# A change to a kernel

A Trainium2 kernel in raw Bass. Each change is traced through the code before it is run; then its result is given, and at the end why.

## The inputs

From the reference program:

~~~python
D_MODEL = 1024
BATCH = 1
SEQ = 128
DEPTH = 2
DEC_BATCH = 1
DEC_SEQ = 256
PAST_LEN = 128
GRID_W = 64
EPS = 1e-6
NEG_INF = -1e30
CONV_W = 5
CHUNK = 64
SSD_HEADS = 4
SSD_HEAD_DIM = 64
SSD_WIDTH = SSD_HEADS * SSD_HEAD_DIM
SSD_GROUPS = 2
SSD_STATE = 64
SSD_CONV_CH = SSD_WIDTH + 2 * SSD_GROUPS * SSD_STATE
SSD_COLS = SSD_WIDTH + SSD_CONV_CH + 2 * SSD_HEADS
GDN_HEADS = 4
GDN_HEAD_DIM = 64
GDN_WIDTH = GDN_HEADS * GDN_HEAD_DIM
GDN_COLS = 4 * GDN_WIDTH + 4 * GDN_HEADS
FNET_GROUPS = 4
FNET_GROUP_DIM = 64
FNET_WIDTH = FNET_GROUPS * FNET_GROUP_DIM
FNET_COLS = FNET_WIDTH
ATT_HEADS = 4
ATT_KV_HEADS = 2
ATT_REP = ATT_HEADS // ATT_KV_HEADS
ATT_HEAD_DIM = 64
ATT_WIDTH = ATT_HEADS * ATT_HEAD_DIM
ATT_COLS = ATT_WIDTH + 2 * ATT_KV_HEADS * ATT_HEAD_DIM
WINDOW = 128
ABLOCK = 128
ROPE_THETA = 10000.0
MIX_WIDTH = SSD_WIDTH + GDN_WIDTH + FNET_WIDTH + ATT_WIDTH
IN_COLS = SSD_COLS + GDN_COLS + FNET_COLS + ATT_COLS
PEER_HEADS = 8
PEER_NKEYS = 128
~~~

The reference program's inputs, by name, type and shape:

~~~text
x_prompt: float32 [1, 128, 1024]
x_sample: float32 [1, 256, 1024]
cache_k: float32 [1, 2, 128, 2, 64]
cache_v: float32 [1, 2, 128, 2, 64]
state_ssd: float32 [1, 2, 2, 4, 64, 64]
state_gdn: float32 [1, 2, 2, 4, 64, 64]
c: float32 [1, 1024]
c_ctx: float32 [1024]
w_mod: float32 [2, 1024, 6144]
b_mod: float32 [2, 6144]
norm1_w: float32 [2, 1024]
norm2_w: float32 [2, 1024]
w_in: float32 [2, 1024, 2584]
w_out: float32 [2, 1024, 1024]
ssd_conv_w: float32 [2, 5, 512]
ssd_conv_b: float32 [2, 512]
ssd_A_log: float32 [2, 2, 4]
ssd_dt_bias: float32 [2, 2, 4]
ssd_D: float32 [2, 4]
ssd_norm_w: float32 [2, 256]
gdn_conv_w: float32 [2, 5, 768]
gdn_conv_b: float32 [2, 768]
gdn_A_log: float32 [2, 2, 4]
gdn_dt_bias: float32 [2, 2, 4]
gdn_norm_w: float32 [2, 64]
q_norm_w: float32 [2, 64]
k_norm_w: float32 [2, 64]
att_sink: float32 [2, 4]
peer_w_q: float32 [2, 1024, 2048]
peer_keys: float32 [2, 8, 2, 128, 128]
peer_u: float32 [2, 16384, 1024]
peer_v: float32 [2, 16384, 1024]
~~~

## The kernel

This version passes the check below. Parts that the changes do not touch are left out, as marked.

~~~python
from contextlib import ExitStack
import numpy as np
import concourse.bass as bass
from concourse import mybir
F32 = mybir.dt.float32
U32 = mybir.dt.uint32
ALU = mybir.AluOpType
ACT = mybir.ActivationFunctionType
AX_X = mybir.AxisListType.X
P = 128
D = 1024
DC = D // P
DEPTH = 2
# ... lines 14 to 19 left out
LEVELS = 7
# ... lines 21 to 27 left out
GROUP_TILES = [[0], [1, 2]]
UNITS = [(0, 0), (1, 0), (0, 1), (1, 1)]
HB = 4
# ... lines 31 to 36 stand in the diff
LANES = P // GROUPS
WCOLS = 4
WCOL_WIDTH = STEP * LANES + LANES
WB = 256
WRING = 2
def seq_tiles(u):
    first = [0, 1, 3, 4][u]
    return [(first + i, t) for i, t in enumerate(GROUP_TILES[UNITS[u][0]])]
def constants():
    i = np.arange(P)
# ... lines 47 to 52 stand in the diff
    for flip in (0, 1):
        for l in range(LEVELS):
            same = (i[:, None] >> (l + 1)) == (i[None, :] >> (l + 1))
            m = same & (((i[:, None] >> l) & 1) == 0) & (((i[None, :] >> l) & 1) == 1)
            lv.append(m.T if flip else m)
# ... lines 58 to 64 left out
    parts["chan"] = chan.reshape(P, -1)
    for name, L in (("dftP", 128), ("dftS", 256)):
        k = np.arange(L)
        a = 2 * np.pi * (np.outer(k, k) % L) / L
        cs = np.stack([np.cos(a), -np.sin(a)], 0) / np.sqrt(L * HD)
        parts[name] = cs.reshape(2, L // P, P, L).transpose(2, 1, 0, 3).reshape(P, -1)
# ... lines 71 to 73 left out
    parts["blk"] = blk
# ... lines 75 to 78 left out
    rope = np.stack([np.cos(ang), np.sin(ang)], 1)
    parts["rope"] = rope.reshape(2, P, 2, 32).transpose(1, 0, 2, 3).reshape(P, -1)
    dist = np.abs(np.arange(256)[:, None] - np.arange(256)[None, :])
    wm = np.where(dist <= 128, 0, NEG)
# ... lines 83 to 89 stand in the diff
        at += a.shape[1]
    return np.concatenate([a.astype(np.float32) for a in parts.values()], 1), where, levels
FRONT = [("conv", 4), ("conv", 5), ("tok", 0), ("conv", 6), ("conv", 7), ("tok", 1), ("conv", 0), ("conv", 1), ("l2", 0), ("tok", 2),
         ("conv", 2), ("conv", 3), ("conv", 8), ("conv", 9), ("tok", 3), ("turn", 0), ("fnet", 10), ("fnet", 11), ("turn", 1)]
CONV_ORDER = [j for kind, j in FRONT if kind == "conv"]
CONV_BEFORE = {j: CONV_ORDER[n - 2] for n, j in enumerate(CONV_ORDER) if n >= 2}
SAMPLE_WEAVE = {
    "norm1": ([2], 2), "proj": ([1, 1, 0, 1, 1, 1, 1, 0, 1, 1, 0, 1, 1, 1, 0, 1, 0, 1, 0], 1),
    "intra0": ([1, 1, 0, 1, 1, 1, 1, 1, 1, 0], 0), "intra1": ([1, 1, 0, 1, 1, 1, 0, 1, 0, 0], 1),
    "scan": ([0, 0, 1, 0, 1, 0, 1, 0], 1), "fnet": ([], 1), "attp": ([1], 1), "att0": ([0, 1, 1], 0), "att1": ([0, 1, 1], 0),
    "query": ([3] + [0, 1, 1, 1] * 4, 1), "topk0": ([3], 0), "topk1": ([1], 0)}
PROMPT_WEAVE = {
    "norm1": ([2], 3), "proj": ([3] * 19, 2), "intra0": ([1, 1, 2, 2, 2, 2, 2, 2, 2, 2], 2), "scan": ([0, 0, 0, 0, 0, 0, 3], 4),
    "fnet": ([], 2), "attp": ([1], 2), "att0": ([1, 1, 1], 1), "out": ([0] + [1] * 6, 0),
    "query": ([2] + [0, 1] * 8, 0), "topk0": ([12], 0)}
def mix_points(u):
    g, nt = UNITS[u][0], len(GROUP_TILES[UNITS[u][0]])
    if u:
        weave = SAMPLE_WEAVE if g else PROMPT_WEAVE
# ... lines 109 to 115 stand in the diff
                pts.append(((stage, k), within[k] if k < len(within) else 0))
            pts.append((stage, end))
        return pts
    pts = []
    def add(stage, inner, w, end=0):
# ... lines 121 to 126 stand in the diff
    pts.append(("proj", 5))
    add("intra0", [0, 1, 2, 3, 4, 5, 6, 7, 8, 9], 5, 3)
    add("scan", [6, 7], 5, 5)
    add("fnet", [], 1, 5)
    add("attp", [0], 4, 5)
    add("att0", range(3), 4, 3)
    add("out", range(8), 2 * nt, 2)
    add("query", range(17), 2 * nt, 4)
    add("topk0", [0], 2, 4)
    return pts
def stages_of(u):
    return [k for k, _ in mix_points(u) if isinstance(k, str)]
def schedule():
    main = [("const",), ("layer", 0)]
# ... lines 141 to 147 stand in the diff
            for q, t in seq_tiles(u - 1):
                own += [("u", q, t, i, i + 1, (h,)) for i in range(STEPS) for h in range(2)]
            for q, t in seq_tiles(u - 1):
                own += [("gelu", q, t)] + [("v", q, t, i, i + 1, (h,)) for i in range(STEPS) for h in range(2)] + [("end", u - 1, q, t)]
        pts = mix_points(u)
        if u == 0:
# ... lines 154 to 165 stand in the diff
            upto[u, k] = len(side) + n
        side += own
# ... lines 168 to 176 stand in the diff
        main.append(("u", q, t, 0, STEPS, (0, 1)))
    for q, t in seq_tiles(3):
        main += [("gelu", q, t), ("v", q, t, 0, STEPS, (0, 1)), ("end", 3, q, t)]
    main.append(("final",))
    return main, side, upto
SHARED = {
    "setup_full": ["x_full_", "mod_full", "modacc_full"],
# ... lines 184 to 191 left out
    "setup_copied": ["c_silu", "x_copied_", "x_out_copied", "modrow_copied"],
# ... lines 193 to 198 left out
    "act_tail": ["squares", "rms_read", "h_ready", "h2_copied", "q_copied", "s_copied", "gate_exp", "gelu_done", "wT_copied"],
    "dve_setup": ["init", "mod_copied", "modA_ready"],
# ... lines 201 to 209 left out
def build(nc, a, outs, seen):
    noted, counts = {}, {}
    _, CW, _ = constants()
# ... lines 213 to 218 left out
    with ExitStack() as ctx:
        def sb(name, shape, dt=F32):
            return ctx.enter_context(nc.sbuf_tensor("sb_" + name, shape, dt))
# ... lines 222 to 226 left out
        def tick(name, key=0, by=1):
            s = SEMAPHORE_OF.get(name, name)
            counts[s] = counts.get(s, 0) + by
            noted[name, key] = counts[s]
            return sem(s), by
        def done(name, key=0):
            return sem(SEMAPHORE_OF.get(name, name)), seen[name, key] if seen else 1
# ... lines 234 to 239 left out
        cst = sb("cst", [P, sum(w for _, w in CW.values())])
        def con(name, i=0, n=None):
            o, w = CW[name]
            n = w if n is None else n
            return cst[:, o + i * n:o + i * n + n]
        lvl = sb("lvl", [P, 2, LEVELS, P], mybir.dt.uint8)
        ident, ones, blk = con("ident"), con("ones"), con("blk")
        xT = sb("xT", [P, DC, 3 * P])
        hT = sb("hT", [P, DC, 2 * P])
        wring = sb("wring", [P, WRING, DC, WB])
# ... lines 250 to 254 left out
        modT = sb("modT", [P, DEPTH, 48, 2])
        modA = sb("modA", [P, DEPTH, 2, DC, 2])
        colT = sb("colT", [P, DEPTH, 64])
        keysT = sb("keysT", [P, 16, P])
        h2 = sb("h2", [P, 2, D])
# ... lines 260 to 265 left out
        gatew = sb("gatew", [P, 3, SLOTS])
        dots = sb("dots", [P, 3, SLOTS])
# ... lines 268 to 274 stand in the diff
        zs = sb("zs", [P, 2, 2, 256])
        qkv = sb("qkv", [P, 2, 512])
# ... lines 277 to 285 left out
        ycat = dec[:, :, :, :].rearrange("p a b c -> p a (b c)")
# ... lines 287 to 296 left out
        hst = sb("hst", [P, 2, P])
        sgd = sb("sgd", [P, 2, 2, HD])
# ... lines 299 to 304 stand in the diff
        i16f = ke[:, :, :].rearrange("p i (a b) -> p (i a) b", b=16).rearrange("p (k r) b -> p k r b", k=4)
        topk = tok[:, :, :].rearrange("p a b -> p (a b)")
# ... lines 307 to 314 left out
        pb = ctx.enter_context(nc.psum_tensor("pb", [P, 6, 512], F32))
        pv = ctx.enter_context(nc.psum_tensor("pv", [P, 2, 512], F32))
# ... lines 317 to 323 left out
        def bc2(ap, n):
            return ap.unsqueeze(len(ap.shape)).to_broadcast(tuple(ap.shape) + (n,))
        def dims(u):
            g, l = UNITS[u]
            nt = len(GROUP_TILES[g])
            return g, l, nt, nt * P, g * P
# ... lines 330 to 350 left out
        def h2_of(t):
            return h2[:, max(t - 1, 0), :]
        def engine_schedule(items, stages):
            ran = [0]
            def gap(u, *point):
                point = point[0] if len(point) == 1 else point
                while ran[0] < upto[u, point]:
                    it = side[ran[0]]
                    ran[0] += 1
                    items.get(it[0], lambda *x: None)(*it[1:])
            def run():
                for it in sched:
                    if it[0] == "mix":
                        stages.get(it[1], lambda u: None)(it[2])
                        gap(it[2], it[1])
                    elif it[0] == "drain":
                        gap(it[1], "drain")
# ... lines 368 to 376 stand in the diff
        BORROWED = RING * D // (DC * WB)
        def block_slot(b):
            return b % (WRING + BORROWED) if b < FIRST else (b - FIRST) % WRING
        def block_buffer(b):
# ... lines 381 to 384 left out
            return ring[:, rows * (k - WRING):rows * (k - WRING) + rows, :].rearrange("p a b -> p (a b)") \
                .rearrange("p (c n) -> p c n", n=WB)
# ... lines 387 to 420 left out
        def _(pe):
# ... lines 422 to 428 left out
            def mm(out, lhsT, rhs, start=True, stop=True):
                return nc.tensor.matmul(out, lhsT, rhs, start=start, stop=stop)
# ... lines 431 to 436 left out
                nblk[0] += 1
                return b, block_buffer(b)
# ... lines 439 to 465 stand in the diff
                        fold()
                    unfolded.append((l, k))
                    if k in (7, 23):
                        fold()
            def transpose_rows(src, nk, banks, full, until, key):
                for k in range(nk):
                    take([banks[k]], (until, (key, k)))
                    for i in range(4):
                        last = tr(pb[:, banks[k], i * P:i * P + P], src[:, (4 * k + i) * P:(4 * k + i + 1) * P])
                    last.then_inc(*tick(full, (key, k)))
            def sum_squares(u, which):
                g, l, nt, NC, c0 = dims(u)
                pe.wait_ge(*done("squares", (u, which)))
                take([0], ("rms_read", (u, which)))
                for c in range(DC):
# ... lines 481 to 497 stand in the diff
                        last = mm(pb[:, i, 0:24], hT[:, c, i * P:i * P + P], wsm[:, c, :], start=c == 0, stop=c == DC - 1)
                    last.then_inc(*tick("raw_full", (u, i)))
            def sums(u):
                g, l, nt, NC, c0 = dims(u)
                pe.wait_ge(*done("lat_ready", u))
                take([2], ("sums_copied", u))
                for i in range(nt):
                    for d in range(2):
                        dst = pb[:, 2, i * 32:i * 32 + 16].rearrange("p (m d h) -> p m d h", m=2, d=2)[:, :, d, :]
                        src = lat[:, i, :].rearrange("p (m d h) -> p m d h", m=2, d=2)[:, :, d, :]
                        mm(dst, con("tri", d, P), src)
                    last = mm(pb[:, 2, i * 32 + 16:i * 32 + 32], ones, lat[:, i, :])
                last.then_inc(*tick("sums_full", u))
            def turn(u, bank, js, full, until):
                g, l, nt, NC, c0 = dims(u)
                for i in range(nt):
                    take([bank], (until, (u, i)))
                    for n, j in enumerate(js):
                        last = tr(pb[:, bank, n * P:n * P + P], cv[:, j, i * P:i * P + P])
                    last.then_inc(*tick(full, (u, i)))
            def st_proj(u):
                g, l, nt, NC, c0 = dims(u)
# ... lines 520 to 522 left out
                for point, (kind, k) in enumerate(FRONT):
                    if kind in ("conv", "fnet"):
                        if k % 2 == 0:
                            b, w = next_block("w_in", l, k // 2)
                        half = k % 2
                        take([half], ("proj_copied", (u, k)))
# ... lines 529 to 534 left out
                    elif kind == "tok":
                        b, w = next_block("w_in", l, 6 + k)
                        for i in range(nt):
                            bank = 2 + tiles % 4
# ... lines 539 to 563 left out
            def st_intra(u, i):
                g, l, nt, NC, c0 = dims(u)
# ... lines 566 to 585 left out
                for d in range(2):
                    pe.wait_ge(*done("beta_diag", (u, i, d)))
                    take([4 + d], ("n_ready", (u, i, d)))
                    mm(pb[:, 4 + d, :], ones, big_at(4096 + 512 * d, 512)).then_inc(*tick("beta_full", (u, i, d)))
# ... lines 590 to 644 left out
            def st_scan(u):
                g, l, nt, NC, c0 = dims(u)
# ... lines 647 to 660 left out
                else:
# ... lines 662 to 669 left out
                    for turn in range(2):
                        for d in range(2):
# ... lines 672 to 695 left out
                            if turn == 0:
                                take([0], ("h_updated", (u, d)))
                                mm(pb[:, 0, 0:256], tok[:, i, 256:384], xe[:, d, :]).then_inc(*tick("dh_full", (u, d)))
# ... lines 699 to 714 left out
            def st_fnet(u):
                g, l, nt, NC, c0 = dims(u)
# ... lines 717 to 732 left out
            def st_attp(u):
                g, l, nt, NC, c0 = dims(u)
# ... lines 735 to 741 left out
                if g:
                    pe.wait_ge(*done("small_in_vc", (u, 1)))
                    take([2], ("kcT_copied", u))
                    tr(pb[:, 2, 0:P], vc[:, 0, :]).then_inc(*tick("kcT_full", u))
                    pe.wait_ge(*done("kcT_copied", u))
                pe.wait_ge(*done("qkT_copied", (u, nt - 1)))
            def st_att(u, i):
                g, l, nt, NC, c0 = dims(u)
# ... lines 750 to 763 left out
                for h in range(HEADS):
                    pe.wait_ge(*done("pT_copied", (u, i, h)))
                    gr = h // 2
# ... lines 767 to 772 left out
            def st_out(u):
                g, l, nt, NC, c0 = dims(u)
# ... lines 775 to 791 left out
            def scores(u, k):
                g, l, nt, NC, c0 = dims(u)
# ... lines 794 to 796 left out
                for i in range(nt):
                    bank = 2 * (k % 2) + i
# ... lines 799 to 803 left out
            def st_query(u):
                g, l, nt, NC, c0 = dims(u)
# ... lines 806 to 828 left out
            def item_gelu(q, t):
# ... lines 830 to 832 left out
            def item_v(q, t, i0, i1, halves):
                nv, n = v_before["v", q], rows_before(phase_of["v", q])
                if i0 == 0 and 0 in halves:
# ... lines 836 to 838 left out
                    else:
                        pe.wait_ge(*done("mod_copied", (1, 1)))
                for i in range(i0, i1):
                    for h in halves:
# ... lines 843 to 845 left out
                        for k in range(2):
                            for gr in range(GROUPS):
                                j = h * HB + gr
# ... lines 849 to 852 left out
                                last = mm(pv[gr * LANES:gr * LANES + LANES, k, :], wcol[:, i % WCOLS, o:o + LANES],
# ... lines 854 to 856 left out
            def item_end(u, q, t):
# ... lines 858 to 863 left out
            def item_final():
                pe.wait_ge(*done("x_added2", (5, 1)))
                for t in range(3):
                    for k in range(2):
                        n = 2 * t + k
                        take([n], ("x_out_copied", (t, k)))
                        for c in range(4):
                            last = tr(pb[:, n, c * P:c * P + P], xT[:, 4 * k + c, t * P:t * P + P])
                        last.then_inc(*tick("x_out_full", (t, k)))
            def st_topk(u, i):
                q = seq_tiles(u)[i][0]
                gap(u, f"topk{i}", 0)
# ... lines 876 to 887 stand in the diff
            step, stepped = stepper("act_step")
            def fn(out, in_, f=ACT.Copy, **kw):
                return nc.scalar.activation(out, in_, f, **kw)
            def small(dst, src, name, key):
# ... lines 892 to 900 stand in the diff
            def item_layer(l):
# ... lines 902 to 907 stand in the diff
                for d in range(2):
                    small(stn[:, d * P:d * P + P].rearrange("q (g n) -> q g n", g=2)[0:64],
                          a["state_ssd"][0, l, d].rearrange("(g r) p n -> r p g n", r=2)[0], "st", (u, d, 0))
                    small(stn[:, d * P:d * P + P].rearrange("q (g n) -> q g n", g=2)[64:128],
                          a["state_ssd"][0, l, d].rearrange("(g r) p n -> r p g n", r=2)[1], "st", (u, d, 1))
                    for par in range(2):
                        small(sgd[64 * par:64 * par + 64, d],
                              a["state_gdn"][0, l, d].rearrange("(pair par) k v -> par k pair v", par=2)[par],
                              "sgd", (u, d, par))
                small(vc[:, 0, :], a["cache_k"][0, l].rearrange("s h d -> s (h d)"), "vc", (u, 0))
                small(vc[:, 1, :], a["cache_v"][0, l].rearrange("s h d -> s (h d)"), "vc", (u, 1))
# ... lines 919 to 928 stand in the diff
                        act.wait_ge(*done("x_copied_", ((u, i), 1)))
                elif which == 0:
                    for q, t in seq_tiles(u - 2):
# ... lines 932 to 938 stand in the diff
                        act.wait_ge(sem(name), counts[name])
                fn(big_at(0, DC, NC), xT[:, :, c0:c0 + NC], ACT.Square).then_inc(*tick("squares", (u, which)))
# ... lines 941 to 946 stand in the diff
                sh = 24 * which
                for c in range(DC):
                    last = fn(hT[:, c, 0:NC], hT[:, c, 0:NC], ACT.Identity, scale=modA[:, l, which, c, g:g + 1],
                              bias=modT[:, l, sh + c, g:g + 1])
# ... lines 951 to 971 stand in the diff
                    act.wait_ge(*done("raw_full", (u, i)))
                    fn(raw[:, i, :], pb[:, i, 0:24]).then_inc(*tick("raw_copied", (u, i)))
# ... lines 974 to 984 left out
                for point, (kind, k) in enumerate(FRONT):
                    if kind == "conv":
# ... lines 987 to 992 left out
                        waiting.append(k)
                    elif kind == "fnet":
                        act.wait_ge(*done("proj_full", (u, k)))
                        fn(fnx[:, k - 10, 0:NC], pb[:, k % 2, 0:NC]).then_inc(*tick("proj_copied", (u, k)))
                    elif kind == "tok":
                        for i in range(nt):
                            act.wait_ge(*done("tokcols_full", (u, k, i)))
                            src = pb[:, 2 + tiles % 4, 0:WB]
                            tiles += 1
                            last = (fn(zs[:, i, k, :], src, ACT.Silu) if k < 2 else
                                    fn(qkv[:, i, (k - 2) * WB:(k - 2) * WB + WB], src))
# ... lines 1004 to 1026 left out
            def st_intra(u, i):
                g, l, nt, NC, c0 = dims(u)
# ... lines 1029 to 1046 left out
            def st_scan(u):
                g, l, nt, NC, c0 = dims(u)
                if g == 0:
# ... lines 1050 to 1054 left out
                    for d in range(2):
                        for r in range(4):
                            gr, rr = r // 2, r % 2
# ... lines 1058 to 1078 left out
            def st_fnet(u):
                g, l, nt, NC, c0 = dims(u)
# ... lines 1081 to 1086 left out
                for t in range(nt):
                    act.wait_ge(*done("fnet_full", (u, t)))
                    fn(ycat[:, t, 512:768], pb[:, 4 + t, 0:256]).then_inc(*tick("fnet_copied", (u, t)))
            def st_attp(u):
                g, l, nt, NC, c0 = dims(u)
# ... lines 1092 to 1109 left out
            def st_att(u, i):
                g, l, nt, NC, c0 = dims(u)
# ... lines 1112 to 1123 left out
            def st_out(u):
                g, l, nt, NC, c0 = dims(u)
                for i in range(nt):
                    for k in range(2):
                        act.wait_ge(*done("y_full_T", ((u, i), k)))
                        fn(hT[:, 4 * k:4 * k + 4, i * P:i * P + P], pb[:, 2 * i + k, :].rearrange("p (a b) -> p a b", b=P)) \
# ... lines 1130 to 1135 stand in the diff
                    for k in range(2):
                        act.wait_ge(*done("h2_full", (u, i, k)))
# ... lines 1138 to 1143 left out
                for j in range(16):
# ... lines 1145 to 1148 left out
                    gap(u, "query", 1 + j)
# ... lines 1150 to 1152 left out
            def st_topk(u, i):
                gap(u, f"topk{i}", 0)
                act.wait_ge(*done("best_shifted", (u, i)))
                t = GROUP_TILES[UNITS[u][0]][i]
# ... lines 1157 to 1161 left out
            def item_gelu(q, t):
# ... lines 1163 to 1172 left out
            def item_v(q, t, i0, i1, halves):
# ... lines 1174 to 1179 left out
            def item_final():
                for t in range(3):
# ... lines 1182 to 1184 left out
                    act.wait_ge(*done("x_out_copied", (t, 1)))
                    dst = outs["yp"][0] if t == 0 else outs["ys"][0, (t - 1) * P:t * P, :]
# ... lines 1187 to 1198 stand in the diff
        def _(dve):
            step, stepped = stepper("dve_step")
            tt, ts, stt = dve.tensor_tensor, dve.tensor_scalar, dve.scalar_tensor_tensor
            def item_const():
                dve.memset(cinP[:, :, :], 0.0)
                dve.memset(cinS[:, :, :], 0.0)
                dve.memset(wcol[:, :, :], 0.0)
                dve.memset(c15[:, :], 15)
                dve.memset(epsc[:, :], EPS).then_inc(*tick("init"))
            def item_modsum(l, which):
# ... lines 1209 to 1233 stand in the diff
                        gap(u, "proj", point)
                        dve.wait_ge(*done("proj_copied", (u, k)))
# ... lines 1236 to 1246 left out
                    elif (kind, k) == ("tok", 0):
                        dve.wait_ge(*done("sums_copied", u))
                        tt(sca[:, 9, 0:nt, 0:16], gct[:, 0:nt, 16:32], gct[:, 0:nt, 0:16], ALU.subtract).then_inc(*tick("to_end", u))
                        gap(u, "proj", point)
                    elif kind == "l2":
                        gap(u, "proj", point)
                    elif (kind, k) == ("tok", 2):
                        gap(u, "proj", point)
# ... lines 1255 to 1260 left out
                    else:
                        gap(u, "proj", point)
            def softplus(u):
                g, l, nt, NC, c0 = dims(u)
# ... lines 1265 to 1298 left out
            def st_intra(u, i):
                g, l, nt, NC, c0 = dims(u)
# ... lines 1301 to 1313 left out
                for d in range(2):
                    xdt = big_at(3072 + 256 * d, 4, HD)
                    tt(xdt, x4, bc2(spt[:, i, d * 4:d * 4 + 4], HD), ALU.mult).then_inc(*step())
# ... lines 1317 to 1360 left out
                tt(y4, x4, bc2(pr("D"), HD), ALU.mult).then_inc(*step())
# ... lines 1362 to 1385 left out
                for d in range(2):
                    b = bet[:, i, d * 4:d * 4 + 4]
                    tt(big_at(256 * d, 4, HD), v4, bc2(b, HD), ALU.mult).then_inc(*step())
                    dve.wait_ge(*stepped())
                    tt(big_at(512 + 256 * d, 4, HD), k4, bc2(b, HD), ALU.mult).then_inc(*step())
# ... lines 1391 to 1400 left out
            def st_scan(u):
                g, l, nt, NC, c0 = dims(u)
# ... lines 1403 to 1469 left out
                for i in range(nt):
                    for m, src in enumerate((ydg, og)):
                        s4 = src[:, i, :].rearrange(h4, h=4)
                        y = ycat[:, i, 256 * m:256 * m + 256]
                        tt(s4, s4, bc2(sm[:, i, 4 * m:4 * m + 4], HD), ALU.mult).then_inc(*step())
# ... lines 1475 to 1483 left out
            def st_attp(u):
                g, l, nt, NC, c0 = dims(u)
# ... lines 1486 to 1498 left out
                for i in range(nt):
                    x6 = qkv[:, i, 0:384].rearrange("p (h e) -> p h e", h=6)
                    tmp = big_at(1024, 6, HD)
                    tt(tmp, x6, bc2(sm[:, i, 0:6], HD), ALU.mult).then_inc(*step())
# ... lines 1503 to 1524 left out
            def st_att(u, i):
                g, l, nt, NC, c0 = dims(u)
# ... lines 1527 to 1550 left out
                tt(ycat[:, i, 768:1024].rearrange("p (h e) -> p h e", h=4), pb[:, 0, 0:256].rearrange("p (h e) -> p h e", h=4),
                        bc2(sm[:, 7, 0:4], HD), ALU.mult).then_inc(*tick("att_read", (u, i)))
            def st_out(u):
                g, l, nt, NC, c0 = dims(u)
# ... lines 1555 to 1575 left out
            def st_query(u):
                g, l, nt, NC, c0 = dims(u)
# ... lines 1578 to 1636 left out
            def st_topk(u, i):
                g, l, nt, NC, c0 = dims(u)
# ... lines 1639 to 1644 left out
                own = best[:, :, 2 * i:2 * i + 2, :]
# ... lines 1646 to 1661 left out
            def item_u(q, t, i0, i1, halves):
                p = phase_of["u", q]
                if i0 == 0 and 0 in halves:
# ... lines 1665 to 1671 left out
                    dve.tensor_copy(pv[:, :, :], h2_of(t).rearrange("p (a b) -> p a b", a=2)).then_inc(*tick("u_operand", q))
# ... lines 1673 to 1683 left out
            def item_gelu(q, t):
                dve.wait_ge(*done("gelu_done", q))
                tt(dots[:, t, :], dots[:, t, :], gatew[:, t, :], ALU.mult).then_inc(*tick("w_ready", q))
            def item_end(u, q, t):
                g, l = UNITS[u]
                dve.wait_ge(*used(rows_before(phase_of["v", q]) + SLOTS - 1))
                for k in range(2):
                    if q or k:
                        dve.wait_ge(*done("acc_full", (q, 0) if k else (q - 1, 1)))
                    dve.tensor_copy(accv[:, :], pv[:, k, :]).then_inc(*tick("v_summed", (q, k)))
# ... lines 1694 to 1700 left out
            stages = {"norm1": lambda u: norm(u, 0), "proj": st_proj,
# ... lines 1702 to 1705 left out
            gap, run = engine_schedule({"const": item_const, "modsum": item_modsum, "u": item_u, "gelu": item_gelu,
# ... lines 1707 to 1718 left out
def kernel(**inputs):
# ... lines 1720 to 1731 left out
    small = np.concatenate([inputs["w_in"][:, :, DT0:DT0 + 8], inputs["w_in"][:, :, AB0:AB0 + 16]], 2)
# ... lines 1733 to 1745 left out
    for _ in range(2):
# ... lines 1747 to 1750 left out
        for n, (key, shape) in enumerate(OUTPUTS):
            outs[key] = nc.dram_tensor(f"out_{n}", shape, F32, kind="ExternalOutput").ap()
# ... lines 1753 to 1757 left out
~~~

## The check

Each version is built for the chip and then run in the instruction-level simulator with its race detector on. The run must end, and the outputs must be finite and agree with the reference within bounds. A version can fail by a data race, a semaphore race, a deadlock, NaN or inf, wrong values, a read of memory that it has not written, or a refusal by the build. The simulator fills memory that was never written with NaN and refuses most reads of bytes that still belong to an earlier tile.

## Change 1, to the kernel above

~~~diff
--- before.py
+++ after.py
@@ -31,6 +31,7 @@
 STEP = 2 * HB
 RING = 12
 STEPS = SLOTS // STEP
+FIRST_CONSTS = 2 * P + 2
 CELLS = [(0, 1, 16, 0), (1, 4, 8, 16), (4, 8, 4, 40), (8, 16, 2, 56)]
 NCELLS = 72
 GROUPS = 4
@@ -47,6 +48,7 @@
     parts = {}
     parts["ident"] = np.eye(P)
     parts["ones"] = np.ones((P, P))
+    parts["fold"] = np.stack([i % 32 == r for r in (0, 1)], 1)
     parts["tri"] = np.concatenate([i[:, None] <= i[None, :], i[:, None] >= i[None, :]], 1)
     parts["negm"] = np.concatenate([np.where(i[:, None] <= i[None, :], 0, NEG), np.where(i[:, None] >= i[None, :], 0, NEG)], 1)
     lv = []
@@ -83,7 +85,6 @@
     parts["wmask"] = wm.reshape(2, P, 256).transpose(1, 0, 2).reshape(P, -1)
     parts["iota16"] = np.tile(np.arange(16), (P, 1))
     parts["cell_rows"] = np.tile([at + width * r for a0, a1, width, at in CELLS for r in range(a1 - a0)], (P, 1))
-    parts["fold"] = np.stack([i % 32 == r for r in (0, 1)], 1)
     where, at = {}, 0
     for n, a in parts.items():
         where[n] = (at, a.shape[1])
@@ -109,7 +110,7 @@
         pts = []
         inner = {"norm1": 1, "proj": len(FRONT), "scan": 8, "attp": 1, "out": 8, "query": 17}
         inner.update({f"intra{i}": 10 for i in range(nt)} | {f"att{i}": 3 for i in range(nt)} | {f"topk{i}": 1 for i in range(nt)})
-        for stage in (["load", "norm1", "proj"] + [f"intra{i}" for i in range(nt)] + ["scan", "fnet", "attp"]
+        for stage in ((["norm0", "load"] if u == 1 else ["load", "norm0"]) + ["norm1", "proj"] + [f"intra{i}" for i in range(nt)] + ["scan", "fnet", "attp"]
                       + [f"att{i}" for i in range(nt)] + ["out", "query"] + [f"topk{i}" for i in range(nt)]):
             within, end = weave.get(stage, ([], 0))
             for k in range(inner.get(stage, 0)):
@@ -121,6 +122,7 @@
         pts.extend(((stage, k), w) for k in inner)
         pts.append((stage, end))
     add("load", [], 0)
+    add("norm0", [], 0)
     add("norm1", [0], 3, 5)
     for k, (kind, _) in enumerate(FRONT):
         pts.append((("proj", k), {"conv": 2 * nt, "tok": 2 * nt, "fnet": nt, "l2": 2, "turn": 2}[kind]))
@@ -141,7 +143,8 @@
     side, upto = [], {}
     for u in range(len(UNITS)):
         if u == 0:
-            own = [("modblocks", 0, k, k + 1) for k in range(8, 24)] + [("modsum", 0, 1)]
+            own = [("modblocks", 0, k, k + 1) for k in range(8)] + [("modsum", 0, 0)]
+            own += [("modblocks", 0, k, k + 1) for k in range(8, 24)] + [("modsum", 0, 1)]
             own += [("modblocks", 1, k, k + 1) for k in range(24)] + [("modsum", 1, 0), ("modsum", 1, 1)]
         else:
             own = []
@@ -154,12 +157,16 @@
             first = [n for n, (k, _) in enumerate(pts) if k == "proj"][0]
             pts = [(k, w if n > first else 0) for n, (k, w) in enumerate(pts)]
         total, steps, past, n = sum(w for _, w in pts), sum(it[0] in ("u", "v", "modblocks") for it in own), 0, 0
+        ahead = 8 if u == 0 else 0
+        steps -= ahead
         assert u == 0 or total == steps
         for k, w in pts:
             past += w
             ran = sum(it[0] in ("u", "v", "modblocks") for it in own[:n])
-            while n < len(own) and (own[n][0] not in ("u", "v", "modblocks") or ran + 1 <= past / total * steps + 1e-6):
-                if own[n][0] in ("gelu", "end", "modsum") and not isinstance(k, str):
+            if u == 0 and k == ("norm1", 0):
+                n = ahead + 1
+            while n < len(own) and (own[n][0] not in ("u", "v", "modblocks") or ran + 1 - ahead <= past / total * steps + 1e-6):
+                if n < ahead or own[n][0] in ("gelu", "end", "modsum") and not isinstance(k, str):
                     break
                 ran += own[n][0] in ("u", "v", "modblocks")
                 n += 1
@@ -168,9 +175,12 @@
         for st in stages_of(u):
             if st == "load" and u == 2:
                 main.append(("layer", 1))
-            main.append(("mix", st, u))
-            if (st, u) == ("load", 0):
-                main += [("modblocks", 0, 0, 8), ("modsum", 0, 0)]
+            if (st, u) == ("out", 0):
+                main.append(("samplerows",))
+            if (st, u) == ("topk0", 0):
+                main.append(("mix", "norm0", 1))
+            if (st, u) != ("norm0", 1):
+                main.append(("mix", st, u))
         main.append(("drain", u))
         upto[u, "drain"] = len(side)
     for q, t in seq_tiles(3):
@@ -268,7 +278,6 @@
         epsc = sb("epsc", [P, 1])
         cinP = sb("cinP", [P, 2, P + 4])
         cinS = sb("cinS", [P, 2, 2 * P + 4])
-        modrow = cinS[:, 0, 2:2 + WB]
         cpad = cinS[:, 1, 2:2 + WB].rearrange("p (a b) -> p a b", b=32)
         cv = sb("cv", [P, 10, 2 * P])
         fnx = sb("fnx", [P, 2, 2 * P])
@@ -299,6 +308,7 @@
         kTt = solW[:, 0, 0:384].rearrange("p (a b) -> p a b", b=P)
         qTt = solW[:, 1, :].rearrange("p (i a b) -> p i a b", i=2, a=2)
         vc = sb("vc", [P, 2, P])
+        modrow = [cinS[:, 0, 2:2 + WB], vc[:, :, :].rearrange("p a b -> p (a b)")]
         sm = sb("sm", [P, 8, 8])
         v16 = xe[:, :, :].rearrange("p i (a b) -> p (i a) b", b=16).rearrange("p (k r) b -> p k r b", k=4)
         i16u = sb("i16u", [P, 8, 16], U32)
@@ -368,9 +378,13 @@
                     else:
                         items.get(it[0], lambda *x: None)(*it[1:])
             return gap, run
-        def modps(l):
-            return pv[:, 0, 96 * l:96 * l + 96]
-        modacc = pv[:, 1, 0:WB]
+        def modps(l, k0, k1, b):
+            return pv[:, b, WB + 48 * l + 2 * k0:WB + 48 * l + 2 * k1]
+        def modacc(k):
+            return pv[:, k % 2, 0:WB]
+        def mod_before(l, k, by):
+            n = 24 * l + k - by
+            return (n // 24, n % 24) if n >= 0 else None
         block = ctx.enter_context(nc.Block())
         NBLOCKS = 2 * 24 + 4 * (10 + 4 + 8)
         FIRST = 2 * 24 + (10 + 4 + 8)
@@ -439,27 +453,28 @@
             def release_block(b, name, key):
                 noted["last use of block", b] = (name, key)
             def item_const():
-                pe.wait_ge(*done("small_in_cst"))
+                pe.wait_ge(*done("small_in_first"))
                 pe.wait_ge(*done("init"))
                 pe.wait_ge(*done("c_silu"))
             unfolded = []
             def fold():
                 l, k = unfolded.pop()
                 pe.wait_ge(*done("modrow_copied", (l, k)))
-                if k == 0 and l:
-                    pe.wait_ge(*done("mod_copied", (l - 1, 1)))
                 for half in range(2):
-                    j = 2 * k + half
-                    last = mm(modps(l)[:, 2 * j:2 * j + 2], modrow[:, half * P:half * P + P], con("fold"))
+                    last = mm(modps(l, k - k % 2, k - k % 2 + 2, k % 2)[:, 2 * half:2 * half + 2], modrow[k % 2][:, half * P:half * P + P], con("fold"))
                 last.then_inc(*tick("mod_full", (l, k)))
             def item_modblocks(l, k0, k1):
                 for k in range(k0, k1):
                     b, w = next_block("w_mod", l, k)
-                    if k or l:
-                        pe.wait_ge(*done("modrow_copied", (l, k - 1) if k else (l - 1, 23)))
+                    if mod_before(l, k, 2):
+                        pe.wait_ge(*done("modrow_copied", mod_before(l, k, 2)))
+                    if (l, k) == (0, 8):
+                        pe.wait_ge(*done("mod_copied", (0, 0)))
+                    if l and k == 0:
+                        pe.wait_ge(*done("mod_copied", (l - 1, 1)))
                     for c in range(DC):
                         gr = c % 4
-                        last = mm(modacc[32 * gr:32 * gr + 32, :], cpad[:, c, :], w[:, c, :], start=c < 4, stop=c >= 4)
+                        last = mm(modacc(k)[32 * gr:32 * gr + 32, :], cpad[:, c, :], w[:, c, :], start=c < 4, stop=c >= 4)
                     last.then_inc(*tick("modacc_full", (l, k)))
                     release_block(b, "modacc_full", (l, k))
                     if unfolded:
@@ -481,17 +496,20 @@
                     last = mm(pb[:, 0, 0:NC], ones, big_at(0, DC, NC)[:, c, :], start=c == 0, stop=c == DC - 1)
                 last.then_inc(*tick("rms_full", (u, which)))
             def st_load(u):
-                g, l, nt, NC, c0 = dims(u)
-                if l == 0:
-                    for i in range(nt):
-                        pe.wait_ge(*done("small_in_x", (u, nt - 1)))
-                        transpose_rows(ycat[:, i, :], 2, [2 * i, 2 * i + 1], "x_full_", "x_copied_", (u, i))
+                if u == 0:
+                    pe.wait_ge(*done("small_in_x", 0))
+                    transpose_rows(ycat[:, 0, :], 2, [0, 1], "x_full_", "x_copied_", (0, 0))
+            def item_samplerows():
+                pe.wait_ge(*done("small_in_xs", 1))
+                for i in range(2):
+                    transpose_rows(h2[:, i, :], 2, [2 + 2 * i, 3 + 2 * i], "x_full_", "x_copied_", (1, i))
             def st_norm1(u):
-                sum_squares(u, 0)
                 gap(u, "norm1", 0)
             def raw_columns(u):
                 g, l, nt, NC, c0 = dims(u)
                 pe.wait_ge(*done("small_in_layer", l))
+                if u == 0:
+                    pe.wait_ge(*done("small_in_cst"))
                 for i in range(nt):
                     take([i], ("raw_copied", (u, i)))
                     for c in range(DC):
@@ -876,12 +894,13 @@
                 pe.wait_ge(*done("idx_rows", u))
                 take([4], ("idxT_copied", q))
                 tr(pb[:, 4, 0:P], idxrow[:, i, :]).then_inc(*tick("idxT_full", q))
-            stages = {"load": st_load, "norm1": st_norm1, "proj": st_proj,
+            stages = {"load": st_load, "norm0": lambda u: sum_squares(u, 0), "norm1": st_norm1, "proj": st_proj,
                       "intra0": lambda u: st_intra(u, 0), "intra1": lambda u: st_intra(u, 1), "scan": st_scan,
                       "fnet": st_fnet, "attp": st_attp, "att0": lambda u: st_att(u, 0), "att1": lambda u: st_att(u, 1),
                       "out": st_out, "query": st_query, "topk0": lambda u: st_topk(u, 0),
                       "topk1": lambda u: st_topk(u, 1)}
-            gap, run = engine_schedule({"const": item_const, "modblocks": item_modblocks, "gelu": item_gelu, "v": item_v, "end": item_end, "final": item_final}, stages)
+            gap, run = engine_schedule({"const": item_const, "modblocks": item_modblocks, "samplerows": item_samplerows, "gelu": item_gelu,
+                                        "v": item_v, "end": item_end, "final": item_final}, stages)
             run()
         @block.scalar
         def _(act):
@@ -892,9 +911,9 @@
                 act.dma_start(dst, src).then_inc(*tick("small_in_" + name, key, 16))
             def item_const():
                 small(cT[:, :, :].rearrange("p g c -> p (g c)"), a["cT"], "cT", 0)
-                small(cst[:, :], a["cst"], "cst", 0)
+                small(cst[:, 0:FIRST_CONSTS], a["cst"][:, 0:FIRST_CONSTS], "first", 0)
+                small(ycat[:, 0, :], a["x_prompt"][0], "x", 0)
                 small(colT[:, :, :], a["cols"].rearrange("l p n -> p l n"), "cols", 0)
-                small(lvl[:, :, :, :].rearrange("p a b c -> p (a b c)"), a["lvl"], "lvl", 0)
                 act.wait_ge(*done("small_in_cT", 0))
                 act.wait_ge(*done("init"))
                 fn(cpad[:, :, 0:2], cT[:, :, :].rearrange("p g c -> p c g"), ACT.Silu).then_inc(*tick("c_silu"))
@@ -902,6 +921,11 @@
                 if l:
                     act.wait_ge(*done("mix_done", 2 * l - 1))
                 small(lay[:, :], a["layer"][l], "layer", l)
+                if l == 0:
+                    small(cst[:, FIRST_CONSTS:], a["cst"][:, FIRST_CONSTS:], "cst", 0)
+                    small(lvl[:, :, :, :].rearrange("p a b c -> p (a b c)"), a["lvl"], "lvl", 0)
+                    for i in range(2):
+                        small(h2[:, i, :], a["x_sample"][0, i * P:i * P + P, :], "xs", i)
                 small(keysT[:, :, :].rearrange("p a b -> p (a b)"), a["keysT"][l], "keys", l)
             def load_state(u):
                 g, l, nt, NC, c0 = dims(u)
@@ -919,10 +943,10 @@
             def item_modblocks(l, k0, k1):
                 for k in range(k0, k1):
                     act.wait_ge(*done("modacc_full", (l, k)))
-                    if k or l:
-                        act.wait_ge(*done("mod_full", (l, k - 1) if k else (l - 1, 23)))
-                    fn(modrow[:, :], modacc).then_inc(*tick("modrow_copied", (l, k)))
-            def norm(u, which):
+                    if mod_before(l, k, 2):
+                        act.wait_ge(*done("mod_full", mod_before(l, k, 2)))
+                    fn(modrow[k % 2], modacc(k)).then_inc(*tick("modrow_copied", (l, k)))
+            def squares(u, which):
                 g, l, nt, NC, c0 = dims(u)
                 if which == 0 and l == 0:
                     for i in range(nt):
@@ -932,7 +956,7 @@
                         act.wait_ge(*done("x_added2", (q, 1)))
                 else:
                     act.wait_ge(*done("x_added", (u, 7)))
-                if u:
+                if u > 1 and which == 0:
                     act.wait_ge(*done("mix_done", u - 1))
                 if which and g == 0:
                     for name in ("out_k", "out_v", "out_ssd", "out_gdn"):
@@ -941,6 +965,8 @@
                 act.wait_ge(*done("rms_full", (u, which)))
                 fn(big_at(2048, NC), pb[:, 0, 0:NC], ACT.Sqrt, scale=1.0 / D, bias=epsc[:, 0:1]) \
                     .then_inc(*tick("rms_read", (u, which)))
+            def norm(u, which):
+                g, l, nt, NC, c0 = dims(u)
                 gap(u, "query" if which else "norm1", 0)
                 act.wait_ge(*done("h_normed", (u, which)))
                 act.wait_ge(*done("modA_ready", (l, which)))
@@ -951,21 +977,25 @@
                 last.then_inc(*tick("h_ready", (u, which)))
             def st_load(u):
                 g, l, nt, NC, c0 = dims(u)
-                if u:
+                if u > 1:
                     act.wait_ge(*done("mix_done", u - 1))
-                if l == 0:
-                    for i in range(nt):
-                        small(ycat[:, i, :], a["x_prompt"][0] if g == 0 else a["x_sample"][0, i * P:i * P + P, :], "x", (u, i))
-                    for i in range(nt):
-                        for k in range(2):
-                            act.wait_ge(*done("x_full_", ((u, i), k)))
-                            fn(xT[:, 4 * k:4 * k + 4, c0 + i * P:c0 + i * P + P],
-                                    pb[:, 2 * i + k, :].rearrange("p (a b) -> p a b", b=P)) \
-                                        .then_inc(*tick("x_copied_", ((u, i), k)))
+                if u == 0:
+                    columns_of_x(0, 0, 0)
+            def columns_of_x(u, i, bank):
+                t = GROUP_TILES[UNITS[u][0]][i]
+                for k in range(2):
+                    act.wait_ge(*done("x_full_", ((u, i), k)))
+                    fn(xT[:, 4 * k:4 * k + 4, t * P:t * P + P], pb[:, bank + k, :].rearrange("p (a b) -> p a b", b=P)) \
+                        .then_inc(*tick("x_copied_", ((u, i), k)))
+            def item_samplerows():
+                for i in range(2):
+                    columns_of_x(1, i, 2 + 2 * i)
             def st_proj(u):
                 g, l, nt, NC, c0 = dims(u)
                 cin = cinS if g else cinP
                 if g:
+                    if u == 1:
+                        act.wait_ge(*done("mod_full", (1, 23)))
                     load_state(u)
                 act.wait_ge(*done("small_in_layer", l))
                 for i in range(nt):
@@ -1130,6 +1160,7 @@
                             .then_inc(*tick("yT_copied", ((u, i), k)))
             def st_query(u):
                 g, l, nt, NC, c0 = dims(u)
+                squares(u, 1)
                 norm(u, 1)
                 def rows_back(i):
                     t = GROUP_TILES[g][i]
@@ -1187,12 +1218,13 @@
                     act.dma_start(dst, ring[:, t, :]).then_inc(*tick("out_y", t, 16))
                 for name in ("out_y", "out_ssd", "out_gdn", "out_k", "out_v"):
                     act.wait_ge(sem(name), counts[name])
-            stages = {"load": st_load, "norm1": lambda u: norm(u, 0), "proj": st_proj,
+            stages = {"load": st_load, "norm0": lambda u: squares(u, 0), "norm1": lambda u: norm(u, 0), "proj": st_proj,
                       "intra0": lambda u: st_intra(u, 0), "intra1": lambda u: st_intra(u, 1), "scan": st_scan,
                       "fnet": st_fnet, "attp": st_attp, "att0": lambda u: st_att(u, 0), "att1": lambda u: st_att(u, 1),
                       "out": st_out, "query": st_query, "topk0": lambda u: st_topk(u, 0), "topk1": lambda u: st_topk(u, 1),
                       }
-            gap, run = engine_schedule({"const": item_const, "layer": item_layer, "modblocks": item_modblocks, "gelu": item_gelu, "v": item_v,
+            gap, run = engine_schedule({"const": item_const, "layer": item_layer, "modblocks": item_modblocks,
+                                        "samplerows": item_samplerows, "gelu": item_gelu, "v": item_v,
                                         "final": item_final}, stages)
             run()
         @block.vector
@@ -1209,25 +1241,32 @@
                 dve.wait_ge(*done("small_in_cols"))
                 dve.wait_ge(*done("mod_full", (l, 23 if which or l else 7)))
                 j0, j1 = (16, 48) if which else (0, 16)
-                tt(modT[:, l, j0:j1, :], modps(l)[:, 2 * j0:2 * j1].rearrange("p (a b) -> p a b", b=2),
-                   bc2(colT[:, l, j0:j1], 2), ALU.add).then_inc(*tick("mod_copied", (l, which)))
+                for b in range(2):
+                    last = tt(modT[:, l, j0:j1, :].rearrange("p (m b h) c -> p b m h c", b=2, h=2)[:, b],
+                              modps(l, j0 // 2, j1 // 2, b).rearrange("p (m h c) -> p m h c", h=2, c=2),
+                              bc2(colT[:, l, j0:j1].rearrange("p (m b h) -> p b m h", b=2, h=2)[:, b], 2), ALU.add)
+                last.then_inc(*tick("mod_copied", (l, which)))
                 dve.wait_ge(*done("mod_copied", (l, which)))
                 stt(modA[:, l, which, :, :], modT[:, l, 8 + 24 * which:16 + 24 * which, :], 1.0,
                     bc2(colT[:, l, 48 + 8 * which:56 + 8 * which], 2), ALU.add, ALU.mult).then_inc(*tick("modA_ready", (l, which)))
             def norm(u, which):
                 g, l, nt, NC, c0 = dims(u)
-                gap(u, "query" if which else "norm1", 0)
+                if u:
+                    gap(u, "query" if which else "norm1", 0)
                 dve.wait_ge(*done("rms_read", (u, which)))
                 r = big_at(2048, NC)
                 dve.reciprocal(r, r).then_inc(*step())
                 dve.wait_ge(*stepped())
                 tt(hT[:, :, 0:NC], xT[:, :, c0:c0 + NC], bc1(r, DC), ALU.mult).then_inc(*tick("h_normed", (u, which)))
+                if u == 0:
+                    gap(u, "query" if which else "norm1", 0)
             def st_proj(u):
                 g, l, nt, NC, c0 = dims(u)
                 cin = cinS if g else cinP
                 dve.wait_ge(*done("small_in_layer", l))
                 if u == 0:
                     dve.wait_ge(*done("small_in_lvl"))
+                    dve.wait_ge(*done("small_in_cst"))
                 softplus(u)
                 for point, (kind, k) in enumerate(FRONT):
                     if kind == "conv":
~~~

### Trace

1. The hunks, in order.
 - `FIRST_CONSTS = 2 * P + 2` = 258.
 - `fold` moves to third place in `parts`, columns 256 to 257 of `cst`.
 - `mix_points` gains a `norm0` stage; for u=1 it stands before `load`. Unit 0 gets `add("norm0", [], 0)`.
 - `schedule`: eight modblocks and `modsum 0 0` move from `main` into unit 0's `own`; `ahead = 8`; `samplerows` and an early `norm0` for unit 1 go into `main`.
 - `modrow` becomes a pair: `cinS[:, 0, 2:258]` and all of `vc` (2*128 = 256 columns).
 - `modps`/`modacc` are split over PSUM banks `pv[:,0]` and `pv[:,1]` by block parity; `mod_before` is added.
 - PE: `item_const`, `fold`, `item_modblocks`, `st_load`, `item_samplerows`, `st_norm1`, `raw_columns`.
 - ACT: split constant loads, sample rows into `h2`, `squares` split from `norm`, `columns_of_x`, a `mod_full (1,23)` wait.
 - DVE: `item_modsum` in two halves, `norm` gap order, a `small_in_cst` wait.

2. Constants. `ident` is 0:128, `ones` 128:256, `fold` 256:258, so the first DMA covers exactly these. Early PE users are `fold()` (`con("fold")`), transposes (`ident`) and `sum_squares` (`ones`). `item_const` waits `small_in_first`. Later `tri`, `negm` and the rest need `small_in_cst`; PE waits for it in `raw_columns` at u=0 and DVE in `st_proj` at u=0. ACT reads of `cst` in printed lines: none. The `cst` DMA sits in `("layer", 0)`, next in `main` after `const`. This closes by the two added waits, if `raw_columns` precedes `sums`, whose call site is left out; `sums` needs `lat_ready`, which comes from DVE's `softplus` after DVE's own `small_in_cst` wait, so that closes too.

3. `schedule` for u=0. `own` = 8 blocks (0..7), modsum(0,0) at index 8, 16 blocks, modsum(0,1), 24 blocks, two modsums. `steps` counts 48, minus 8 gives 40. Points: load, norm0, ("norm1",0), norm1, proj... Weights up to the first proj string are 0. At load: n=0, ran=0; the condition is 0+1-8 <= 0, true, then `n < ahead` breaks. So none at load or norm0. At ("norm1",0), n=9: blocks 0..7 and modsum(0,0). `ran` was computed before n was raised, as 0. Then own[9] is a block: ran+1-8 = -7 <= 0, not broken since n=9 is not below 8.

4. Does the stale `ran` overrun? `ran = sum(... own[:n])` stands before `if u == 0 and k == ("norm1", 0): n = ahead + 1`. At this point the loop admits blocks until ran+1-8 > 0: ran 0..7 admits eight more blocks, n=17. Blocks 8..15 run in the same gap. Those are in order and before their modsum; at the next point `ran` is recomputed as 16, 16+1-8=9 > small budget, so it pauses until the budget catches up. This changes timing only, unless the gap's position matters. At the last point past/total=1: ran+1-8 <= 40 allows 48. All run; modsums wait for string points, the last being `topk0`, so a trailing modsum is admitted there. `drain` also covers the rest.

5. Order in unit 0's norm1. PE: `sum_squares(0,0)` in norm0, then gap. ACT: `squares(0,0)` ends with `rms_read`; `norm` runs the gap, then waits `h_normed`. DVE: waits `rms_read`, writes `hT`, ticks `h_normed`, then runs the gap with `modsum(0,0)`. ACT's modblocks in that gap need PE's `modacc_full` and, from block 2 on, PE's `mod_full` of block k-2, and blocks 8 on need PE's wait `mod_copied (0,0)`. PE at block 8 waits for DVE's modsum(0,0), which waits `mod_full (0,7)`. Is fold of block 7 issued before PE blocks at block 8? The rule `if k in (7, 23): fold()` folds 7 inside block 7. Its `modrow_copied (0,7)` comes from ACT without dependence on block 8. It closes. After the gap ACT waits `modA_ready`, done by DVE.

6. Does DVE's `item_modsum` read only what is ready? `mod_full (0,7)` covers 0..7 on PE in order. `modps(l, j0//2, j1//2, b)` for which=0: k0=0, k1=8: columns 256+48l .. +16 in each bank. Fold writes `modps(l, k-k%2, k-k%2+2, k%2)`: start 256+48l+2(k-k%2), width 4, then half picks 2. For k=3: 260..264 in bank 1. Read: (m h c) with m = k//2, h, c: column 4m+2h+c. For k=3, m=1: 4..8. Match. modT index j=2k+half = 4m+2b+h, rearranged "(m b h)". Match. Widest: 256+48+48=352, below 512.

7. The rearranged views: `modT[:, l, j0:j1, :].rearrange("p (m b h) c -> p b m h c", ...)[:, b]` gives p m h c, 3 free dims; `bc2(colT... )` gives p m h 2. Three free dims in each. modps is 4m+2h+c with h=2, c=2, shape p 8 2 2. Equal shapes; one PSUM input only. `last` ticks after the second tt; the DVE queue is FIFO, and the first half must have been written before `modA` reads: `mod_copied` is attached to the second op only. Does the second op's completion imply the first's? The Trainium skill says VectorE's queue is strict FIFO and that each op's pipeline drains before the next starts, with one intervening op removing the stale read. The kernel elsewhere ticks only the last of several ops, as in `item_const`'s memsets. It closes.

8. PSUM banks of `pv`. PE writes `modacc(k)` in bank k%2, ACT reads `modacc(k)`, PE folds into the same bank. Sequence by PE: block k matmuls in bank k%2, then fold(k-1) in bank (k-1)%2, then block k+1 in bank (k+1)%2. ACT reads block k from bank k%2 while PE does fold(k-1) and block k+1, both in the other bank. Fold(k) first waits `modrow_copied (l,k)`. Block k+2 in bank k%2 waits `modrow_copied (k)`, by `mod_before(l,k,2)`. So ACT's bank is never PE's at the same time. At k=7, fold(6), fold(7), each in its own waited bank; block 8 in bank 0.

9. DVE's read of both banks in modsum(0,0): PE's next write is block 8, held by `mod_copied (0,0)`. ACT's reads: copy 7 precedes `mod_full (0,7)`. modsum(0,1) waits `mod_full (0,23)`; the next PE write is (1,0), held by `mod_copied (0,1)`. modsum(1,0) uses `23 if which or l`, all of layer 1 done; the next `pv` writer is DVE's `u_operand` or the like, later on DVE. Closed.

10. Accumulation bits. `modacc` start=True clears `has_written` over the 2 KiB bank on the quadrants written; the fold columns hold data with bits cleared, and data stays. Each fold matmul uses start and stop both true and finishes alone. Its output covers 128 partitions. It clears bits in the bank, after modacc(k) is complete and read. Nothing accumulates across. Within modacc, `start=c<4` writes quadrant gr once each; no fold interleaves. Closed.

11. `modrow[1]` is `vc`. Writer ACT block k waits `mod_full` of k-2 before overwriting, good. Who else touches `vc` in unit 0? `load_state` fills it in `st_proj` for g=1 only; u=1 waits `mod_full (1,23)`. The last odd block is 23, and fold 22 is earlier on PE. Layer 1's blocks finish by unit 0's drain. `cinS[:,0,2:258]` was likewise used before; cinS conv input for u=1 is written by ACT in st_proj after that wait. In unit 0, does another unit-0 stage write `vc`? The printed use is under `if g:`. Closed on the printed lines. `fold` reads partitions 0..127 of modrow, all written by ACT from modacc, whose four 32-partition groups are written since `cpad` is 32 wide; cpad's cinS memset is under `init`.

12. `mod_before(1,0,2)` = n 22 = (0,22); (1,1) gives (0,23). `mod_before(0,0,2)` is None. The ACT wait `mod_full (0,22)` at (1,0): already folded. Does ACT at block k wait on `mod_full(k-2)`, which PE issues after block k-1? Yes, before block k. No cycle.

13. Sample rows. ACT DMAs to `h2` in `("layer",0)`; `small_in_xs` keys 0 and 1. PE waits only `done("small_in_xs", 1)`. Two DMAs on one semaphore: the count for key 1 is the total of both, 32 if the semaphore is unshared, so reaching it means both are complete. If shared through `SEMAPHORE_OF`, whose lists are partly left out, the builder's group decides. With the old key `small_in_x`, (u, nt-1) was waited the same way. `h2` as `h2_of(t)` uses `max(t-1,0)`: rows for t=0 and t=1 share slot 0. Unit 0's tile t=0 writes `h2` slot 0 in `st_query` (`rows_back`). `samplerows` is placed in `main` before ("out",0), so PE's transposes precede unit 0's query on PE's queue.

14. Is ACT's write to `h2[:,0]` at unit 0's query ordered after PE's transposes read it? ACT runs `item_samplerows` before out, waiting `x_full_` for (1,0) and (1,1), after the transposes completed. Closed. Before that, no writer of h2 in unit 0. The DMA at start precedes all.

15. Banks for sample transposes: PE takes 2..5; ACT reads `bank + k` with 2+2*i: 2,3,4,5. `take` guards the earlier users (att0 of unit 0). Keys `("x_copied_", ((1,i),k))` match `columns_of_x`. xT columns for t=1,2 do not overlap t=0. Closed.

16. Early norm0 of unit 1, before topk0 of unit 0. ACT `squares(1,0)` writes `big_at(0, DC, 256)` = columns 0..2047 and `big_at(2048, 256)`. The removed guard: `if u > 1 and which == 0` no longer waits `mix_done 0`. Does anything in unit 0's query or topk0 use `big` on DVE? The `squares` call has only `x_copied_` waits. DVE's `st_query` and `st_topk` (1578 to 1661) are left out, and `big_at` use there cannot be seen. The printed top-k buffers are `tok`, `ke`, `xe`, `i16u`, `best`. ACT's own `query` end requires scores copied. In `st_query`, unit 0's r at 2048 is read by DVE before `h_normed`, which ACT awaited. For unit 0's `big` squares, PE's reads precede `rms_full`.

17. Does `rms_read (1,0)` bank 0 conflict? PE `take([0], ...)` guards. PE at norm0 u=1 stands before unit 0's topk0 and waits `squares (1,0)`, which ACT issues before its topk0 wait; ACT needs `x_copied_`, its own, and `rms_full`. PE bank 0's prior user is the transpose behind `h2_full`, copied by ACT at the end of query. No cycle. The point list for u=1 has `norm0` first; `gap(1,"norm0")` then runs early, before unit 0's `drain`. `upto[1,"norm0"]` indexes `side` past unit 0's items, so any remaining unit 0 items run then, and unit 1's too. Is that harmful?

18. For u=1, norm0 is a string with `weave.get("norm0", ([],0))`, weight 0, past=0. own begins with ("u", 0, 0, ...): ran+1 <= 0 fails, so n=0 and `upto` = end of unit 0's side. So the gap completes unit 0's side only: layer 1 tail blocks and modsums. PE: block tail needs ACT reaching the same gap, as the engines share `main`. DVE has no `norm0` stage but `gap` still runs in its place. But unit 0's `topk0` points come later with `upto[0, ...]` already passed, so no-op. For u=2,3 `norm0` sits after `load`, normal. Unit 0's layer 1 modblocks in this gap stay on all engines in the same order. Closed.

19. `st_load` for u=1: no-op on PE and ACT. `norm(1,0)` DVE waits `rms_read`, writes hT; `hT` for unit 0's query must be done: PE's query matmuls precede `squares`' `rms_full` on PE in program order, and ACT's `rms_read` follows. Closed. For which=1 with u=1 the old `mix_done` wait is implied by earlier waits; ACT's removed `mix_done 0` in `load` also guarded unit 0's state against `load_state`; there ACT waits `mod_full` only. `stn`, `sgd`, `vc` have users in unit 0's scan; for `stn` and `sgd`, ACT's `squares(0,1)` in unit 0's query waits for `out_ssd` and `out_gdn`. Closed.

20. Unit 1's `norm` on ACT overwrites hT after `h_normed`. `ycat` in DMA `x` for unit 0: fresh. `xs` no longer uses ycat. `raw`, `zs`, `qkv` written by ACT in unit 1's proj without `mix_done 0`: unit 0's DVE readers of these are before `out`, ahead of `scores`. `tok`-based `topk` is used by DVE in topk0; ACT awaits `best_shifted (0,0)` in unit 0's topk0, before unit 1's proj. A read that may remain after `best_shifted` is PE's transpose of `idxrow`. Printed code does not show a bare overlap.

21. Weighing. Schedule counts, bank parity, fold layout and the new waits hold. The stale `ran` runs eight extra blocks early, harmless to correctness. The riskiest new access is ACT's early `squares(1,0)` into `big` without `mix_done 0`, against unit 0's hidden DVE tail; the printed top-k aliases do not include `big`, and bank 0 is closed by `take([0], ("rms_read", (u, which)))`. The forecast is a pass, with a data race on `big` as the remaining doubt.

Verdict before the run: it passes the check (chance of passing: 70 in 100).

### Result

The version passed the check. It also gave the right result on a Trainium2 chip.

## Why change 1 passed

A near version failed with a data race:

~~~text
PsumBankConflict: PSUM bank conflict (core 0): Activation READ(pv) and the earlier PE WRITE(pv) both use PSUM bank 7, partitions 0-31, and nothing orders them: the earlier instruction is PE instruction #29 and engine Activation is only synchronized with PE instructions through #24.
Prior Instruction I-6501 :  PE Matmult out=[dt.float32@pv_set+768:[[1024, 32], [1, 256]]] in=[dt.float32@sb_wring_set+3072:[[4096, 128], [1, 256]], dt.float32@sb_cinS_set+390:[[520, 128], [1, 32]]] start_tensor_calc=False stop_tensor_calc=True tile_size=(128, 32) tile_position=(0, 0) 
[cut]
~~~

From that version to this one:

~~~diff
--- before.py
+++ after.py
@@ -379,8 +379,8 @@
                         items.get(it[0], lambda *x: None)(*it[1:])
             return gap, run
-        def modps(l):
-            return pv[:, 0, 96 * l:96 * l + 96]
+        def modps(l, k0, k1, b):
+            return pv[:, b, WB + 48 * l + 2 * k0:WB + 48 * l + 2 * k1]
         def modacc(k):
-            return pv[:, 1, k % 2 * WB:k % 2 * WB + WB]
+            return pv[:, k % 2, 0:WB]
         def mod_before(l, k, by):
             n = 24 * l + k - by
@@ -461,9 +461,6 @@
                 l, k = unfolded.pop()
                 pe.wait_ge(*done("modrow_copied", (l, k)))
-                if k == 0 and l:
-                    pe.wait_ge(*done("mod_copied", (l - 1, 1)))
                 for half in range(2):
-                    j = 2 * k + half
-                    last = mm(modps(l)[:, 2 * j:2 * j + 2], modrow[k % 2][:, half * P:half * P + P], con("fold"))
+                    last = mm(modps(l, k - k % 2, k - k % 2 + 2, k % 2)[:, 2 * half:2 * half + 2], modrow[k % 2][:, half * P:half * P + P], con("fold"))
                 last.then_inc(*tick("mod_full", (l, k)))
             def item_modblocks(l, k0, k1):
@@ -472,4 +469,8 @@
                     if mod_before(l, k, 2):
                         pe.wait_ge(*done("modrow_copied", mod_before(l, k, 2)))
+                    if (l, k) == (0, 8):
+                        pe.wait_ge(*done("mod_copied", (0, 0)))
+                    if l and k == 0:
+                        pe.wait_ge(*done("mod_copied", (l - 1, 1)))
                     for c in range(DC):
                         gr = c % 4
@@ -1241,6 +1242,9 @@
                 dve.wait_ge(*done("mod_full", (l, 23 if which or l else 7)))
                 j0, j1 = (16, 48) if which else (0, 16)
-                tt(modT[:, l, j0:j1, :], modps(l)[:, 2 * j0:2 * j1].rearrange("p (a b) -> p a b", b=2),
-                   bc2(colT[:, l, j0:j1], 2), ALU.add).then_inc(*tick("mod_copied", (l, which)))
+                for b in range(2):
+                    last = tt(modT[:, l, j0:j1, :].rearrange("p (m b h) c -> p b m h c", b=2, h=2)[:, b],
+                              modps(l, j0 // 2, j1 // 2, b).rearrange("p (m h c) -> p m h c", h=2, c=2),
+                              bc2(colT[:, l, j0:j1].rearrange("p (m b h) -> p b m h", b=2, h=2)[:, b], 2), ALU.add)
+                last.then_inc(*tick("mod_copied", (l, which)))
                 dve.wait_ge(*done("mod_copied", (l, which)))
                 stt(modA[:, l, which, :, :], modT[:, l, 8 + 24 * which:16 + 24 * which, :], 1.0,
~~~

The easiest place to break is ACT's copy of one modulation block while PE already accumulates the next. `mod_before(l, k, 2)` lets PE run one block ahead, so nothing orders ACT's read of block k against PE's matmuls of block k+1. `return pv[:, k % 2, 0:WB]` makes this safe by giving neighbouring blocks different PSUM banks.

The near version used `pv[:, 1, k % 2 * WB:k % 2 * WB + WB]`, disjoint columns of one bank. The message's write at `pv_set+768` is 512 + 256, the second half of that bank, so an odd block. `cinS_set+390` is 260 + 2 + 128, which is c = 4. Eight transposes, eight square sums and eight matmuls of block 0 make 24, so #29 is likely block 1's c = 4, unordered with ACT's copy of block 0.

The deciding rule, in the message and on the skill's PSUM page, goes by bank and quadrant, not address. No chip run of the near version is shown; that page says such accesses raise `PSUM_COLLISION` when they overlap in time.

The split also puts each fold in its own block's bank, after `modrow_copied`. As both banks now take accumulations, DVE's reads are kept apart from PE by the waits on `mod_copied (0, 0)` and `mod_copied (l - 1, 1)`.

The trace in hindsight. The forecast was right. Step 8 decided it: "ACT's bank is never PE's at the same time" holds block by block. Step 9 closes DVE's reads.

Step 7: "shape p 8 2 2" is true only for which=1. For which=0, j runs 0 to 16, so the shape is p 4 2 2; the operands still agree. That step also cites the drain without the page's warning that it is no visibility fence; the case here has one intervening op and a wait on it.

Steps 16, 19 and 20 rested partly on left-out DVE and PE lines, and step 9's "or the like" on a guess. Step 17's "and unit 1's too" is false, as step 18 works out: n is 0 at that point, so only unit 0's items run. Step 19 gives `vc` users in unit 0's scan; no printed line shows one, and step 11 had found its printed use only under `if g:`. The simulator pass settles step 16's doubt about `big` without `mix_done` for the checker; the chip run gave the right result.

To carry over. When double-buffering a PSUM accumulator so that PE runs ahead of the engine that copies it out, check that the halves lie in different banks, not just different columns, and recheck every other reader of the bank newly used.
